# A change to a kernel

A Trainium2 kernel in raw Bass. Each change is traced through the code before it is run; then its result is given, and at the end why.

## The inputs

From the reference program:

~~~python
D_MODEL = 1024
BATCH = 1
SEQ = 256
DEPTH = 1
HEAD_DIM = 64
DSA_GROUPS = ((128, 1), (512, 4), (2048, 16))
DSA_HEADS_PER_GROUP = 4
DSA_HEADS = DSA_HEADS_PER_GROUP * len(DSA_GROUPS)
MOBA_HEADS = 8
MOBA_BLOCK = 256
MOBA_TOPK = 3
MOBA_Q_CHUNK = 64
D_FF = ((8 * D_MODEL // 3 + 127) // 128) * 128
DSA_WIDTH = DSA_HEADS * HEAD_DIM
MOBA_WIDTH = MOBA_HEADS * HEAD_DIM
DSA_OUT = DSA_HEADS_PER_GROUP * HEAD_DIM
IN_WIDTH = 3 * DSA_WIDTH + 3 * MOBA_WIDTH + 2 * D_MODEL
EPS = 1e-6
NEG = -1e30
f32 = jnp.float32
DEPTH_2 = 2
N_Q_A = 16
N_KV_A = 2
GROUP_A = N_Q_A // N_KV_A
WINDOW = 128
BLOCK = 128
N_H_B = 16
ROT_DIM = HEAD_DIM // 4
ROPE_THETA = 500000.0
D_FF_2 = -(-8 * D_MODEL // (3 * 256)) * 256
N_MIXERS = 2
N_A = (DEPTH_2 + 1) // 2
N_B = DEPTH_2 // 2
QKV_A = (N_Q_A + 2 * N_KV_A) * HEAD_DIM
QKV_B = 3 * N_H_B * HEAD_DIM
_drawn_inputs = setup_inputs
def setup_inputs(seed=0):
    out = dict(first_inputs(seed))
    for name, value in second_inputs(seed + 1).items():
        if name != "x":
            out[name + "_2"] = value
    return out
def setup_inputs(seed=0):
    import zlib
    import numpy as np
    out = dict(_drawn_inputs(seed))
    spreads = {}
    factors = {'norm_ffn1': 5.695,
     'norm_mix': 6.612,
     'norm_ffn2': 7.26,
     'norm_final': 2.768,
     'ada_b_2': 3.764,
     'norm1_g_2': 4.204,
     'q_norm_a_2': 8.0,
     'k_norm_a_2': 8.0,
     'sinks_a_2': 32.297,
     'norm2_g_2': 6.08}
    for name, (base, spread) in spreads.items():
        noise = np.random.default_rng([zlib.crc32(name.encode()), seed]).standard_normal(out[name].shape)
        drawn = base * np.exp(spread * noise) if base else spread * noise
        out[name] = __import__('jax').numpy.asarray(drawn.astype(out[name].dtype))
    for name, factor in factors.items():
        out[name] = (out[name] * factor).astype(out[name].dtype)
    return out
~~~

## The kernel

This version passes the check below. Parts that the changes do not touch are left out, as marked.

~~~python
from contextlib import ExitStack
import numpy as np
import concourse.bass as bass
from concourse import mybir
F32 = mybir.dt.float32
F32R = mybir.dt.float32r
I32 = mybir.dt.int32
ALU = mybir.AluOpType
ACT = mybir.ActivationFunctionType
AX = mybir.AxisListType
P = 128
T = 256
D = 1024
C = D // P
# ... lines 15 to 18 left out
RING = 3
UNIT = 2048
FFN_UNITS = 3 * PAIRS
SEG = 384
ADA = 1024
ADA_N = 6 * D // ADA
# ... lines 25 to 31 left out
BASE, TOTAL = {}, 0
for _name, _n in STAGES:
    BASE[_name] = TOTAL
    TOTAL += _n
H_BASE, _t = {}, 0
for _name, _n in [("norm0", 8), ("norm1", 8), ("y1", 6), ("merged", 8), ("norm2", 8), ("norm4", 8),
                  ("y2", 8), ("norm5", 8), ("norm6", 8), ("y3", 8), ("norm7", 8)]:
    H_BASE[_name] = _t
# ... lines 40 to 46 left out
C_IDENT, C_ONES, C_BLOCK, C_ROT, C_TRI, C_INVF, C_EPS = 0, 128, 256, 384, 512, 640, 641
# ... lines 48 to 50 left out
def constants():
# ... lines 52 to 66 left out
    dist = np.concatenate([p[:, None] - p[None], 128 + p[:, None] - np.arange(256)[None]], 1).astype(np.float32)
# ... lines 68 to 79 left out
def attention_jobs_1():
    jobs = []
    sa, sb = slopes(12), slopes(8)
    for i in range(4):
        segs = [(h // 2, 6 + h // 2, 12 + h // 2, head_rows(h), head_rows(h), head_rows(h), 1 + g, -8.0 * sa[h])
                for g, h in enumerate((i, 4 + i, 8 + i))]
        jobs.append((True, segs, i // 2))
    for m in range(4):
        segs = [(18 + m, 22 + m, 26 + m, head_rows(h), head_rows(h), head_rows(h), 0, -8.0 * sb[h])
                for h in (2 * m, 2 * m + 1)]
        jobs.append((False, segs, 18 + m))
# ... lines 91 to 98 stand in the diff
        segs = []
        for h in (2 * m, 2 * m + 1):
            kv = h // 8
            segs.append((m, K_DUP + kv, 9, head_rows(h), slice(kv * HD, kv * HD + HD), head_rows(h), 0, 1.0))
        jobs.append((False, segs, m))
    return jobs
def program(nc, inp, out):
    with ExitStack() as ctx:
        def sb(name, shape, dt=F32):
            return ctx.enter_context(nc.sbuf_tensor(name, shape, dt))
        def sem(name):
            return ctx.enter_context(nc.semaphore(name))
# ... lines 111 to 114 left out
        h_hi_t = sb("h_hi_t", [P, C, T], F32R)
        h_lo_t = sb("h_lo_t", [P, C, T], F32R)
# ... lines 117 to 129 left out
        def overlay(name, first, shape, dt=F32):
            return nc.alloc_sbuf_tensor_at(name, shape, dt, offset=at + 4 * first)
        qkv = overlay("qkv", 0, [P, 46, T])
        soft = overlay("soft", 46 * T, [P, 3, 3, SEG])
        probT = overlay("probT", 46 * T + 9 * SEG, [P, 3, SEG])
# ... lines 135 to 149 left out
        ps = ctx.enter_context(nc.psum_tensor("ps", [P, 8, 512], F32))
        ident, ones = const[:, C_IDENT:C_IDENT + P], const[:, C_ONES:C_ONES + P]
# ... lines 152 to 156 left out
        def dist(i):
            return const[:, C_DIST + i * SEG:C_DIST + (i + 1) * SEG]
        w_loaded = [sem(f"w_loaded{i}") for i in range(RING)]
        ada_loaded = [sem(f"ada_loaded{i}") for i in range(3)]
        hi_ready, lo_ready, unit_done = sem("hi_ready"), sem("lo_ready"), sem("unit_done")
        ada_used = sem("ada_used")
        const_in, dist_in, x_loaded, vec_loaded, mask2_in = sem("const_in"), sem("dist_in"), sem("x_loaded"), sem("vec_loaded"), sem("mask2_in")
        cond_in, sinks_in, pos_in = sem("cond_in"), sem("sinks_in"), sem("pos_in")
        vec_ps, vec_ready, cond_ready = sem("vec_ps"), sem("vec_ready"), sem("cond_ready")
        x_ps, x_new = sem("x_ps"), sem("x_new")
        sq_ready, ss_done, std_ready = sem("sq_ready"), sem("ss_done"), sem("std_ready")
        rstd_ready, t_ready = sem("rstd_ready"), sem("t_ready")
        h_hi, h_lo = sem("h_hi"), sem("h_lo")
        silu_done, hid_done, hidhi_done, hidlo_done = (sem("silu_done"), sem("hid_done"), sem("hidhi_done"),
                                                       sem("hidlo_done"))
        acc_done = sem("acc_done")
# ... lines 173 to 178 stand in the diff
        qk_rot, qk_sin, qk_cos, qk_done, k_dup = (sem("qk_rot"), sem("qk_sin"), sem("qk_cos"), sem("qk_done"),
                                                  sem("k_dup"))
        rope_v, rope_s, rope_a = sem("rope_v"), sem("rope_s"), sem("rope_a")
        out_ps, out_ready, stored = sem("out_ps"), sem("out_ready"), sem("stored")
        A = [{n: sem(f"at{k}_{n}") for n in ("scores", "moved", "max", "nmax", "exp", "sink", "esink", "sum", "rcp",
                                             "probs", "turned", "copied", "pv", "out")} for k in (1, 2)]
        S = {n: sem(f"st_{n}") for n in ("z", "zm", "abs", "e", "ln", "sp", "c", "ex", "a", "pv", "out")}
# ... lines 186 to 189 left out
        def ffn_gate(f, p):
            u0 = BASE[f"ffn{f}"]
            return u0 if isinstance(p, int) and p == 0 else p * 3 + (u0 - 1)
        def ffn_down(f, p):
            u0 = BASE[f"ffn{f}"]
            return u0 + FFN_UNITS - 1 if isinstance(p, int) and p == PAIRS - 1 else p * 3 + (u0 + 4)
        def ffn_slots(f, first):
            u0 = BASE[f"ffn{f}"]
# ... lines 198 to 201 left out
        def _(sp):
            sp.dma_start(x_in[:, :, :], inp["x"].rearrange("(t p) d -> p t d", p=P)).then_inc(x_loaded, 16)
            def load(u, slot, src):
                if isinstance(u, int):
                    wait(sp, lo_ready, u - RING + 1)
# ... lines 207 to 279 left out
        def _(act):
# ... lines 281 to 295 left out
            def hi(u, slot, base=None):
                if isinstance(u, int):
                    if u >= TOTAL:
                        return
                    act.wait_ge(w_loaded[slot], 16 * (u // RING + 1))
                    wait(act, unit_done, u - RING + 1)
                else:
                    i, per, first = base
                    act.wait_ge(w_loaded[slot], i * (16 * per // RING) + 16 * (first // RING + 1))
                    act.wait_ge(unit_done, u - (RING - 1))
                act.activation(w_hi[:, slot, :], raw[:, slot, :], ACT.Copy).then_inc(hi_ready, 1)
            def ffn(f):
                def pair(p, par, loop=None):
                    first = loop is None and p == 0
# ... lines 310 to 338 left out
            def norm(n, shift=None, in_place=False, squared=0, then=None):
# ... lines 340 to 342 left out
                act.activation(std[:, :], ps[:, 0, 0:T], ACT.Sqrt, bias=eps, scale=1.0 / D).then_inc(std_ready, 1)
# ... lines 344 to 346 left out
                for c in range(C):
                    act.wait_ge(t_ready, t0 + c + 1)
                    if shift is None:
                        act.activation(h_hi_t[:, c, :], tmp[:, c, :], ACT.Copy).then_inc(h_hi, 1)
                    else:
                        act.activation(h_hi_t[:, c, :], tmp[:, c, :], ACT.Identity, bias=shift[:, c:c + 1]) \
                            .then_inc(h_hi, 1)
                if then is not None:
                    hi(then + RING, then % RING)
# ... lines 356 to 368 stand in the diff
                def exps(j):
                    joint, segs, _ = jobs[j]
                    n = len(segs)
                    b = j % 3
                    act.wait_ge(a["nmax"], j + 1)
                    if joint:
                        act.activation(soft[:, b, 0:n, 0:P], soft[:, b, 0:n, 0:P], ACT.Exp, bias=stat[:, b, 4:5],
                                       scale=0.125, accum_out=stat[:, b, 8:9])
                        act.activation(soft[:, b, 0:n, P:SEG], soft[:, b, 0:n, P:SEG], ACT.Exp, bias=stat[:, b, 6:7],
                                       scale=0.125, accum_out=stat[:, b, 10:11]).then_inc(a["exp"], 1)
                        return
                    if k == 1:
                        act.wait_ge(a["sink"], j + 1)
                        act.activation(stat[:, b, 12:16], stat[:, b, 12:16], ACT.Exp)
                    for s in range(n):
                        act.activation(soft[:, b, s, 0:P], soft[:, b, s, 0:P], ACT.Exp, bias=stat[:, b, 4 + s:5 + s],
                                       scale=0.125, accum_out=stat[:, b, 8 + s:9 + s])
                        i = act.activation(soft[:, b, s, P:SEG], soft[:, b, s, P:SEG], ACT.Exp,
                                           bias=stat[:, b, 6 + s:7 + s], scale=0.125,
                                           accum_out=stat[:, b, 10 + s:11 + s])
                    i.then_inc(a["exp"], 1)
                def copy_probs(j):
# ... lines 391 to 411 stand in the diff
                    if j >= 2:
                        act.wait_ge(S["c"], j - 1)
# ... lines 414 to 421 left out
                def copy_y(j):
                    act.wait_ge(S["pv"], j + 1)
                    for s in range(2):
                        i = act.activation(qkv[head_rows(s), j, :], ps[head_rows(s), 5, s * T:(s + 1) * T], ACT.Copy)
                    i.then_inc(S["out"], 1)
                def step(t):
                    if t < 8:
                        log_sum(t)
                    if 0 <= t - 3 < 8:
                        copy_y(t - 3)
                for n in range(12):
# ... lines 433 to 436 left out
                    act.wait_ge(unit_done, u + 1)
                    first = 8 * (n % 3) + 2 * (n // 3)
# ... lines 439 to 455 left out
            def qk_norm():
                act.wait_ge(proj_out, 23 + 5)
                for a, b in QK_GROUPS:
                    act.activation(qk_sq[:, a:b, :], qkv[:, a:b, :], ACT.Square).then_inc(qk_sq_ready, 1)
# ... lines 460 to 478 left out
            for u in range(RING):
                hi(u, u)
            norm(0, squared=4)
            ffn(0)
# ... lines 483 to 506 stand in the diff
            norm(3, in_place=True)
            norm(4, shift=mod[:, 0, 0:8], then=BASE["qkv_a"] - 1)
            sincos()
# ... lines 510 to 516 stand in the diff
            ffn(2)
            norm(6, shift=mod[:, 1, 0:8], then=BASE["qkv_b"] - 1)
            stick()
# ... lines 520 to 523 left out
        def _(dve):
            V = nc.vector
            def lo(u, slot):
                if isinstance(u, int):
                    if u >= TOTAL:
                        return
                dve.wait_ge(hi_ready, u + 1)
                V.tensor_tensor(w_lo[:, slot, :], raw[:, slot, :], w_hi[:, slot, :].bitcast(F32), ALU.subtract) \
                    .then_inc(lo_ready, 1)
            def ada(n, slot, j, k, layer_start=False, loop=None):
                if loop is None:
                    dve.wait_ge(ada_loaded[slot], 16 * (n // 3 + 1))
                else:
                    i, first = loop
                    dve.wait_ge(ada_loaded[slot], i * 32 + 16 * (first // 3 + 1))
                acc = ada_acc[:, j * ADA:(j + 1) * ADA]
                col = cond[:, k:k + 1] if isinstance(k, int) else cond[:, bass.ds(k, 1)]
                if layer_start:
                    V.tensor_scalar(acc, ada_raw[:, slot, :], col, None, ALU.mult).then_inc(ada_used, 1)
                else:
                    dve.wait_ge(ada_used, n - (ADA_N - 1))
                    V.scalar_tensor_tensor(acc, ada_raw[:, slot, :], col, acc, ALU.mult, ALU.add).then_inc(ada_used, 1)
            def ffn(f):
                def pair(p, par, ada_first=None, loop=None):
                    first = loop is None and p == 0
# ... lines 549 to 559 left out
                    if ada_first is not None:
                        for s in range(ADA_PER):
# ... lines 562 to 565 left out
                            else:
                                ada(loop[0] * 6 + n0, n0 % 3, m % ADA_N, loop[0] + m // ADA_N,
                                    loop=(loop[0], n0))
# ... lines 569 to 602 left out
            def gated_add(c, bank, gate):
                V.scalar_tensor_tensor(xT[:, c, :], ps[:, bank, (c % 2) * T:(c % 2 + 1) * T], gate, xT[:, c, :],
                                       ALU.mult, ALU.add).then_inc(x_new, 1)
            def norm(n, gain, shift=None, in_place=False, then=None):
# ... lines 607 to 620 left out
                for c in range(C):
                    if c + 2 < C:
                        scaled(c + 2)
                    dve.wait_ge(h_hi, H_BASE[f"norm{n}"] + c + 1)
                    V.scalar_tensor_tensor(h_lo_t[:, c, :], tmp[:, c, :], 0.0 if shift is None else shift[:, c:c + 1],
                                           h_hi_t[:, c, :].bitcast(F32), ALU.add, ALU.subtract).then_inc(h_lo, 1)
                if then is not None:
                    lo(then + RING, then % RING)
# ... lines 629 to 635 stand in the diff
                part = slice(MOD_TILES * j, MOD_TILES * (j + 1))
                dve.wait_ge(mod_ps, 3 * layer + j + 1)
                V.tensor_reduce(mod[:, layer, part], ps[:, bank:bank + 4, :].rearrange("p b (t n) -> p (b t) n", t=4),
# ... lines 639 to 641 left out
                V.tensor_tensor(mod[:, layer, part], mod[:, layer, part], bias, ALU.add).then_inc(mod_done, 1)
            def gains(layer, which, gain):
                dve.wait_ge(mod_done, 3 * layer + 2 * which + 1)
# ... lines 645 to 657 stand in the diff
                    joint, segs, _ = jobs[j]
                    n, b = len(segs), j % 3
# ... lines 660 to 666 stand in the diff
                    if joint:
                        V.tensor_reduce(stat[:, b, 0:1], soft[:, b, 0:n, 0:P], AX.XY, ALU.max)
                        V.tensor_reduce(stat[:, b, 2:3], soft[:, b, 0:n, P:SEG], AX.XY, ALU.max).then_inc(a["max"], 1)
                        dve.wait_ge(a["max"], j + 1)
                        V.tensor_scalar(stat[:, b, 4:7:2], stat[:, b, 0:3:2], -0.125, None, ALU.mult) \
# ... lines 672 to 674 left out
                    V.tensor_reduce(stat[:, b, 2:4], soft[:, b, 0:2, P:SEG], AX.X, ALU.max).then_inc(a["max"], 1)
# ... lines 676 to 685 left out
                    V.tensor_scalar(stat[:, b, 4:8], stat[:, b, 0:4], -1.0, None, ALU.mult).then_inc(a["nmax"], 1)
# ... lines 687 to 690 left out
                def back(j):
                    joint, segs, _ = jobs[j]
                    n, b = len(segs), j % 3
                    dve.wait_ge(a["exp"], j + 1)
                    step = 2 if joint else 1
# ... lines 696 to 699 left out
                    V.reciprocal(stat[:, b, 0:4:step], stat[:, b, 8:12:step]).then_inc(a["rcp"], 1)
                    dve.wait_ge(a["rcp"], j + 1)
                    if joint:
                        V.tensor_scalar(soft[:, b, 0:n, 0:P], soft[:, b, 0:n, 0:P], stat[:, b, 0:1], None, ALU.mult)
                        V.tensor_scalar(soft[:, b, 0:n, P:SEG], soft[:, b, 0:n, P:SEG], stat[:, b, 2:3], None,
                                        ALU.mult).then_inc(a["probs"], 1)
                        return
                    for s in range(n):
                        V.tensor_scalar(soft[:, b, s, 0:P], soft[:, b, s, 0:P], stat[:, b, s:s + 1], None, ALU.mult)
# ... lines 709 to 731 stand in the diff
                c2 = float(np.float32(TWO_PI - c1))
                c2 = float(np.frombuffer((np.frombuffer(np.float32(c2).tobytes(), np.uint32) & np.uint32(0xFFFFF000))
                                         .tobytes(), np.float32)[0])
                c3 = float(TWO_PI - c1 - c2)
                dve.wait_ge(pos_in, 16)
                count = [0]
                def chain(i):
                    count[0] += 1
                    i.then_inc(rope_v, 1)
                    dve.wait_ge(rope_v, count[0])
# ... lines 742 to 754 left out
                V.tensor_scalar(rope[:, 5, :], rope[:, 3, :], -1.0, None, ALU.mult).then_inc(rope_s, 1)
# ... lines 756 to 759 left out
            def qk_norm():
# ... lines 761 to 769 left out
                for g, (a, b) in enumerate(QK_GROUPS):
# ... lines 771 to 776 left out
                    V.tensor_tensor(qkv[:, t, :], qkv[:, t, :], cos, ALU.mult).then_inc(qk_cos, 1)
                    dve.wait_ge(qk_sin, g + 1)
                    dve.wait_ge(qk_cos, g + 1)
                    V.tensor_tensor(qkv[:, t, :], qkv[:, t, :], qk_sq[:, t, :], ALU.add).then_inc(qk_done, 1)
            def stick():
                mask = dist(1)
                def masked(j):
                    dve.wait_ge(S["z"], j + 1)
                    wait(dve, S["pv"], j - 3)
# ... lines 786 to 793 left out
                def exponent(j):
                    dve.wait_ge(S["c"], j + 1)
                    V.tensor_tensor(z_buf[:, j % 4], z_buf[:, j % 4], ps[:, 3:5, 0:SEG], ALU.subtract) \
                        .then_inc(S["ex"], 1)
                def step(t):
                    if 0 <= t - 2 < 8:
                        exponent(t - 2)
                    if 0 <= t - 1 < 8:
# ... lines 802 to 819 stand in the diff
                        dve.wait_ge(h_hi, H_BASE["y3"] + c + 1)
                        V.tensor_tensor(h_lo_t[:, c, :], qkv[:, c, :], h_hi_t[:, c, :].bitcast(F32), ALU.subtract) \
                            .then_inc(h_lo, 1)
# ... lines 823 to 828 left out
            for u in range(RING):
                lo(u, u)
            dve.wait_ge(vec_ready, 2)
            dve.wait_ge(cond_ready, 1)
            norm(0, vec_t[:, 0:8])
            ffn(0)
# ... lines 835 to 861 stand in the diff
                V.tensor_tensor(xT[:, 2 * j:2 * j + 2, :], xT[:, 2 * j:2 * j + 2, :],
                                ps[:, j, :].rearrange("p (c n) -> p c n", c=2), ALU.add).then_inc(x_new, 1)
                if j < 3:
                    lo(u + RING, u % RING)
# ... lines 866 to 874 left out
            for j in range(5):
                u = BASE["qkv_a"] + j
                lo(u + RING, u % RING)
            dve.wait_ge(vt_done, 6)
            V.tensor_copy(qkv[:, 9, :], ps[:, 5, 0:T]).then_inc(v_ready, 1)
# ... lines 880 to 886 stand in the diff
                dve.wait_ge(unit_done, u + 1)
                for c in (2 * j, 2 * j + 1):
                    gated_add(c, j, mod[:, 0, 16 + c:17 + c])
                if j < 3:
                    lo(u + RING, u % RING)
# ... lines 892 to 898 left out
            for j in range(4):
                u = BASE["wo_b"] + j
                dve.wait_ge(unit_done, u + 1)
# ... lines 902 to 915 left out
        def _(pe):
            TE = nc.tensor
            def three(dst, slot, cols, x_hi, x_lo, start, last):
                wh, wl = w_hi[:, slot, cols], w_lo[:, slot, cols]
                TE.matmul(dst, wh, x_hi, start=start, stop=False, skip_group_check=True)
                TE.matmul(dst, wh, x_lo, start=False, stop=False, skip_group_check=True)
                return TE.matmul(dst, wl, x_hi, start=False, stop=last, skip_group_check=True)
            def pair_unit(u, slot, bank, h_base=None):
                pe.wait_ge(lo_ready, u + 1)
                for c in range(C):
                    if h_base is not None:
                        pe.wait_ge(h_lo, h_base + c + 1)
                    for m in range(2):
                        i = three(ps[:, bank, m * T:(m + 1) * T], slot, slice(c * T + m * P, c * T + m * P + P),
                                  h_hi_t[:, c, :], h_lo_t[:, c, :], c == 0 and m == 0, c == C - 1)
                i.then_inc(unit_done, 1)
            def rows_unit(u, slot, bank, x_hi, x_lo, first, last):
                pe.wait_ge(lo_ready, u + 1)
                for k in range(2):
                    for n in range(C):
                        i = three(ps[:, bank + n // 2, (n % 2) * T:(n % 2 + 1) * T], slot,
                                  slice(k * D + n * P, k * D + n * P + P), x_hi(k), x_lo(k),
                                  first and k == 0 and n % 2 == 0, last and k == 1)
                i.then_inc(unit_done, 1)
            def ffn(f, h_base):
# ... lines 941 to 944 left out
                def pair(p, par, loop=False):
                    first = not loop and p == 0
# ... lines 947 to 967 left out
                for b in range(4):
# ... lines 969 to 973 left out
                    i.then_inc(acc_done if b < 3 else unit_done, 1)
# ... lines 975 to 980 left out
            def values(tiles, bank):
                for k in range(0, len(tiles), 2):
                    for e, t in enumerate(tiles[k:k + 2]):
                        for jt in range(2):
                            m = TE.transpose(ps[:, bank + k // 2, e * T + jt * P:e * T + jt * P + P],
                                             qkv[:, t, jt * P:(jt + 1) * P], ident)
                    m.then_inc(vt_done, 1)
            def mod_part(layer, j, bank=4):
# ... lines 989 to 992 left out
                for t in range(MOD_TILES):
                    n = MOD_TILES * j + t
                    m = TE.transpose(ps[:, bank + t // 4, (t % 4) * P:(t % 4 + 1) * P],
                                     ada_acc[:, n * P:(n + 1) * P], ident)
                m.then_inc(mod_ps, 1)
# ... lines 998 to 1009 stand in the diff
                    pe.wait_ge(a["probs"], j + 1)
# ... lines 1011 to 1038 stand in the diff
                    wait(pe, S["zm"], j)
                    for s in range(2):
                        r = head_rows(s)
                        TE.matmul(ps[:, 1 + s, 0:T], qkv[r, 8 + j, 0:P], qkv[r, j, :], start=True, stop=True,
                                  skip_group_check=True)
                        m = TE.matmul(ps[:, 1 + s, T:SEG], qkv[r, 8 + j, P:T], qkv[r, j, P:T], start=True, stop=True,
                                      skip_group_check=True)
# ... lines 1046 to 1055 left out
                def pv(j):
                    pe.wait_ge(S["a"], j + 1)
                    pe.wait_ge(v_ready, 6 + j // 2 + 1)
                    wait(pe, S["out"], j)
                    for s in range(2):
                        TE.matmul(ps[:, 5, s * T:(s + 1) * T], qkv[:, 16 + j, 0:P], z_buf[:, j % 4, s, 0:T],
                                  start=(s == 0), stop=False, skip_group_check=True)
                        m = TE.matmul(ps[:, 5, s * T + P:(s + 1) * T], qkv[:, 16 + j, P:T], z_buf[:, j % 4, s, T:SEG],
                                      start=False, stop=True, skip_group_check=True)
                    m.then_inc(S["pv"], 1)
# ... lines 1066 to 1069 left out
                def step(t):
                    if t < 8:
                        z(t)
                    if 0 <= t - 1 < 8:
                        c(t - 1)
                    if 0 <= t - 3 < 8:
                        pv(t - 3)
                for n in range(12):
# ... lines 1078 to 1080 left out
                    if n >= 2:
                        pe.wait_ge(proj_out, 28 + n - 1)
# ... lines 1083 to 1099 left out
            TE.transpose(ps[:, 4, 0:66], vec_in[0:66, 0, :], ident[0:66, 0:66])
            TE.transpose(ps[:, 4, P:P + 96], vec_in[0:96, 1, :], ident[0:96, 0:96]).then_inc(vec_ps, 1)
            norm(0)
            ffn(0, H_BASE["norm0"])
            norm(1)
# ... lines 1105 to 1129 stand in the diff
                if j < 3:
                    mod_part(0, j)
            norm(2)
            ffn(1, H_BASE["norm2"])
# ... lines 1134 to 1138 left out
            pe.wait_ge(proj_out, 23 + 5)
# ... lines 1140 to 1147 left out
            for g, (a, b) in enumerate(QK_GROUPS):
                pe.wait_ge(qk_normed, g + 1)
                for c in range(a, b):
                    m = TE.matmul(ps[:, c // 2, (c % 2) * T:(c % 2 + 1) * T], rot, qkv[:, c, :],
# ... lines 1152 to 1159 stand in the diff
            norm(5)
            ffn(2, H_BASE["norm5"])
            pe.wait_ge(mod_sum, 4)
# ... lines 1163 to 1192 left out
    for name, src in (("wqkv_a", "wqkv_a_2"), ("wo_a", "wo_a_2"), ("wqkv_b", "wqkv_b_2"), ("wo_b", "wo_b_2")):
        arrays[name] = arr(src, 0)
    for i in range(2):
        for name, src in (("ada_w", "ada_w_2"), ("norm1", "norm1_g_2"), ("norm2", "norm2_g_2"), ("w_gate", "w_gate_2"),
                          ("w_up", "w_up_2"), ("w_down", "w_down_2")):
# ... lines 1198 to 1206 left out
~~~

## The check

Each version is built for the chip and then run in the instruction-level simulator with its race detector on. The run must end, and the outputs must be finite and agree with the reference within bounds. A version can fail by a data race, a semaphore race, a deadlock, NaN or inf, wrong values, a read of memory that it has not written, or a refusal by the build. The simulator fills memory that was never written with NaN and refuses most reads of bytes that still belong to an earlier tile.

## Change 1, to the kernel above

~~~diff
--- before.py
+++ after.py
@@ -91,8 +91,13 @@
     return jobs
 STICK_AFTER = [2, 4, 5, 7, 8, 10, 11]
 STREAM_BANKS = (0, 7)
+W_IN_BANKS = [0, 1, 2] * 3 + [0, 1] + [0] * 11 + [2]
+DSA_FIRST = 10
+SCORES, TURNED, PV = 2, 5, 1
 QK_GROUPS = [(0, 4), (4, 8), (8, 9)]
 K_DUP = 33
+def y_tile(n, c):
+    return c + 2 if n == 6 and c >= 4 else c
 def attention_jobs_2():
     jobs = []
     for m in range(8):
@@ -173,6 +178,7 @@
         proj_out = sem("proj_out")
         vt_done, v_ready = sem("vt_done"), sem("v_ready")
         mod_ps, mod_sum, mod_done, modg_done = sem("mod_ps"), sem("mod_sum"), sem("mod_done"), sem("modg_done")
+        up_done = sem("up_done")
         gates_ready, merge_a, merge_b, merge_m = sem("gates_ready"), sem("merge_a"), sem("merge_b"), sem("merge_m")
         qk_sq_ready, qk_ss, qk_std, qk_rstd, qk_normed = (sem("qk_sq_ready"), sem("qk_ss"), sem("qk_std"),
                                                           sem("qk_rstd"), sem("qk_normed"))
@@ -356,13 +362,12 @@
             def split_hi(name, src, n, s, count):
                 act.wait_ge(s, count)
                 for c in range(n):
-                    act.activation(h_hi_t[:, c, :], src(c), ACT.Copy).then_inc(h_hi, 1)
-            done_pairs = [0]
-            def copy_out(stage, j, bank, slot=None):
+                    act.activation(h_hi_t[:, y_tile(n, c), :], src(c), ACT.Copy).then_inc(h_hi, 1)
+            def copy_out(stage, j, bank, function=ACT.Copy):
                 u = BASE[stage] + j
                 act.wait_ge(unit_done, u + 1)
                 act.activation(qkv[:, 2 * j:2 * j + 2, :], ps[:, bank, :].rearrange("p (c n) -> p c n", c=2),
-                               ACT.Copy).then_inc(proj_out, 1)
+                               function).then_inc(proj_out, 1)
                 hi(u + RING, u % RING)
             def attention(k, jobs):
                 a = A[k]
@@ -391,21 +396,25 @@
                     n = len(jobs[j][1])
                     act.wait_ge(a["turned"], j + 1)
                     wait(act, a["pv"], j)
-                    act.activation(probT[:, 0:n, :], ps[:, 3:3 + n, 0:SEG], ACT.Copy).then_inc(a["copied"], 1)
+                    act.activation(probT[:, 0:n, :], ps[:, TURNED:TURNED + n, 0:SEG], ACT.Copy) \
+                        .then_inc(a["copied"], 1)
                 def copy_y(j):
                     joint, segs, dst = jobs[j]
                     act.wait_ge(a["pv"], j + 1)
                     for s in range(1 if joint else len(segs)):
                         src_rows, rows_ = segs[s][4], segs[s][5]
-                        i = act.activation(qkv[rows_, dst, :], ps[src_rows, 6 + s, 0:T], ACT.Copy)
+                        i = act.activation(qkv[rows_, dst, :], ps[src_rows, PV, s * T:(s + 1) * T], ACT.Copy)
                     i.then_inc(a["out"], 1)
-                for step in range(len(jobs) + 3):
-                    if step >= 3:
-                        copy_y(step - 3)
-                    if step < len(jobs):
-                        exps(step)
-                    if 0 <= step - 2 < len(jobs):
-                        copy_probs(step - 2)
+                def step(t):
+                    if k == 1 and t >= 3:
+                        copy_y(t - 3)
+                    if t < len(jobs):
+                        exps(t)
+                    if 0 <= t - 2 < len(jobs):
+                        copy_probs(t - 2)
+                    if k == 0 and t >= 3:
+                        copy_y(t - 3)
+                return step
             def stick():
                 def log_sum(j):
                     act.wait_ge(S["zm"], j + 1)
@@ -483,24 +492,31 @@
             norm(1, then=BASE["w_in"] - 1)
             for j in range(3):
                 copy_out("w_in", j, j)
-            with act.Fori(0, 3) as i:
-                for s in range(6):
+            with act.Fori(0, 2) as i:
+                for s in range(3):
                     u0 = BASE["w_in"] + 3 + s
-                    act.wait_ge(unit_done, i * 6 + (u0 + 1))
-                    act.activation(qkv[:, bass.ds(i * 12 + (2 * (3 + s)), 2), :],
-                                   ps[:, s % 3, :].rearrange("p (c n) -> p c n", c=2), ACT.Copy).then_inc(proj_out, 1)
-                    hi(i * 6 + (u0 + RING), u0 % RING, (i, 6, u0 + RING))
-            for j in range(21, 23):
-                copy_out("w_in", j, j % 3)
-            attention(0, attention_jobs_1())
-            act.wait_ge(proj_out, 23)
-            act.activation(qkv[:, 30:46, :], qkv[:, 30:46, :], ACT.Sigmoid).then_inc(gates_ready, 1)
-            split_hi("y1", lambda c: qkv[:, c if c < 2 else 16 + c, :], 6, A[0]["out"], 8)
-            for j in range(3):
+                    act.wait_ge(unit_done, i * 3 + (u0 + 1))
+                    act.activation(qkv[:, bass.ds(i * 6 + (2 * (3 + s)), 2), :],
+                                   ps[:, s, :].rearrange("p (c n) -> p c n", c=2), ACT.Copy).then_inc(proj_out, 1)
+                    hi(i * 3 + (u0 + RING), u0 % RING, (i, 3, u0 + RING))
+            step = attention(0, attention_jobs_1())
+            for n in range(9, 23):
+                u = BASE["w_in"] + n
+                if n == 22:
+                    act.wait_ge(unit_done, u + 1)
+                    split_hi("y1", lambda c: qkv[:, c if c < 2 else 16 + c, :], 6, A[0]["out"], 8)
+                copy_out("w_in", n, W_IN_BANKS[n], ACT.Sigmoid if n >= 18 else ACT.Copy)
+                if DSA_FIRST <= n < DSA_FIRST + 11:
+                    step(n - DSA_FIRST)
+                if n == 18:
+                    act.wait_ge(proj_out, 18)
+                    act.activation(qkv[:, 30:36, :], qkv[:, 30:36, :], ACT.Sigmoid).then_inc(gates_ready, 1)
+            for j in range(2):
                 hi(BASE["w_up"] + j + RING, (BASE["w_up"] + j) % RING)
             for c in range(C):
                 act.wait_ge(merge_m, c // 2 + 1)
                 act.activation(h_hi_t[:, c, :], qkv[:, 30 + c, :], ACT.Copy).then_inc(h_hi, 1)
+            hi(BASE["w_up"] + 2 + RING, (BASE["w_up"] + 2) % RING)
             project("w_out", 2)
             norm(2, squared=4, then=BASE["ffn1"] - 1)
             ffn(1)
@@ -510,7 +526,9 @@
             for j in range(5):
                 copy_out("qkv_a", j, j)
             qk_norm()
-            attention(1, attention_jobs_2())
+            step = attention(1, attention_jobs_2())
+            for t in range(8 + 3):
+                step(t)
             split_hi("y2", lambda c: qkv[:, c, :], 8, A[1]["out"], 8)
             project("wo_a", 5)
             norm(5, shift=mod[:, 0, 24:32], squared=4, then=BASE["ffn2"] - 1)
@@ -629,7 +647,8 @@
             def split_lo(name, src, n):
                 for c in range(n):
                     dve.wait_ge(h_hi, H_BASE[name] + c + 1)
-                    V.tensor_tensor(h_lo_t[:, c, :], src(c), h_hi_t[:, c, :].bitcast(F32), ALU.subtract) \
+                    h = y_tile(n, c)
+                    V.tensor_tensor(h_lo_t[:, h, :], src(c), h_hi_t[:, h, :].bitcast(F32), ALU.subtract) \
                         .then_inc(h_lo, 1)
             def mod_part(layer, j):
                 bank = 0 if (layer, j) == (1, 0) else 4
@@ -645,13 +664,10 @@
                 scale = mod[:, layer, 8 + 24 * which:16 + 24 * which]
                 V.scalar_tensor_tensor(mod_g[:, layer, which, :], scale, 1.0, gain, ALU.add, ALU.mult) \
                     .then_inc(modg_done, 1)
-            def values(first_count, tiles):
-                for k in range(len(tiles) // 2 + len(tiles) % 2):
-                    two = tiles[2 * k:2 * k + 2]
-                    dve.wait_ge(vt_done, first_count + k + 1)
-                    V.tensor_copy(qkv[:, two[0]:two[0] + len(two), :],
-                                  ps[:, k, 0:T * len(two)].rearrange("p (c n) -> p c n", c=len(two))) \
-                        .then_inc(v_ready, 1)
+            def turned_values(count, tile, bank):
+                dve.wait_ge(vt_done, count + 1)
+                V.tensor_copy(qkv[:, tile:tile + 2, :], ps[:, bank, :].rearrange("p (c n) -> p c n", c=2)) \
+                    .then_inc(v_ready, 1)
             def attention(k, jobs):
                 a = A[k]
                 def front(j):
@@ -660,7 +676,8 @@
                     dve.wait_ge(a["scores"], j + 1)
                     wait(dve, a["turned"], j - 2)
                     for s in range(n):
-                        i = V.scalar_tensor_tensor(soft[:, b, s, :], dist(segs[s][6]), segs[s][7], ps[:, s, 0:SEG],
+                        i = V.scalar_tensor_tensor(soft[:, b, s, :], dist(segs[s][6]), segs[s][7],
+                                                   ps[:, SCORES + s, 0:SEG],
                                                    ALU.mult, ALU.add)
                     i.then_inc(a["moved"], 1)
                     dve.wait_ge(a["moved"], j + 1)
@@ -709,23 +726,38 @@
                         i = V.tensor_scalar(soft[:, b, s, P:SEG], soft[:, b, s, P:SEG], stat[:, b, 2 + s:3 + s], None,
                                             ALU.mult)
                     i.then_inc(a["probs"], 1)
-                for step in range(len(jobs) + 1):
-                    if step < len(jobs):
-                        front(step)
-                    if step >= 1:
-                        back(step - 1)
+                return front, back
             def merge():
+                def gated(b, first, bank, s):
+                    g = qkv[:, first + 2 * b:first + 2 * b + 2, :]
+                    V.tensor_tensor(g, g, ps[:, bank + b, :].rearrange("p (c n) -> p c n", c=2), ALU.mult) \
+                        .then_inc(s, 1)
+                def parts(b):
+                    for c in (2 * b, 2 * b + 1):
+                        dve.wait_ge(h_hi, H_BASE["merged"] + c + 1)
+                        V.tensor_tensor(h_lo_t[:, c, :], qkv[:, 30 + c, :], h_hi_t[:, c, :].bitcast(F32),
+                                        ALU.subtract).then_inc(h_lo, 1)
                 dve.wait_ge(gates_ready, 1)
-                dve.wait_ge(unit_done, BASE["w_up"] + 3)
+                dve.wait_ge(proj_out, 23)
+                dve.wait_ge(unit_done, BASE["w_up"] + 1)
                 for b in range(4):
-                    for first, bank, s in ((30, 0, merge_a), (38, 4, merge_b)):
-                        g = qkv[:, first + 2 * b:first + 2 * b + 2, :]
-                        V.tensor_tensor(g, g, ps[:, bank + b, :].rearrange("p (c n) -> p c n", c=2), ALU.mult) \
-                            .then_inc(s, 1)
+                    gated(b, 30, 4, merge_a)
+                for j in range(2):
+                    lo(BASE["w_up"] + j + RING, (BASE["w_up"] + j) % RING)
+                for b in range(4):
+                    if b < 3:
+                        dve.wait_ge(up_done, b + 1)
+                    else:
+                        dve.wait_ge(unit_done, BASE["w_up"] + 3)
+                    gated(b, 38, 0, merge_b)
                     dve.wait_ge(merge_a, b + 1)
                     dve.wait_ge(merge_b, b + 1)
                     V.tensor_tensor(qkv[:, 30 + 2 * b:32 + 2 * b, :], qkv[:, 30 + 2 * b:32 + 2 * b, :],
                                     qkv[:, 38 + 2 * b:40 + 2 * b, :], ALU.add).then_inc(merge_m, 1)
+                    if b >= 1:
+                        parts(b - 1)
+                parts(3)
+                lo(BASE["w_up"] + 2 + RING, (BASE["w_up"] + 2) % RING)
             def angles():
                 magic = 1.5 * 2.0 ** 23
                 c1 = 6.28125
@@ -802,18 +834,14 @@
                         softplus(t - 1)
                     if t < 8:
                         masked(t)
-                def copy_v(g):
-                    dve.wait_ge(vt_done, 6 + g + 1)
-                    V.tensor_copy(qkv[:, 16 + 2 * g:18 + 2 * g, :],
-                                  ps[:, 6, :].rearrange("p (c n) -> p c n", c=2)).then_inc(v_ready, 1)
                 for n in range(12):
                     u = BASE["qkv_b"] + n
                     if n in STICK_AFTER:
                         step(STICK_AFTER.index(n))
                     lo(u + RING, u % RING)
                     if n in (4, 7, 10):
-                        copy_v(n // 3 - 1)
-                copy_v(3)
+                        turned_values(6 + n // 3 - 1, 16 + 2 * (n // 3 - 1), 6)
+                turned_values(6 + 3, 22, 6)
                 for t in range(len(STICK_AFTER), 11):
                     step(t)
                     for c in (range(t - 2) if t == len(STICK_AFTER) else (t - 3,)):
@@ -835,27 +863,30 @@
             norm(1, vec_t[:, 8:16], then=BASE["w_in"] - 1)
             for j in range(3):
                 lo(BASE["w_in"] + j + RING, (BASE["w_in"] + j) % RING)
-            with dve.Fori(0, 3) as i:
-                for s in range(6):
-                    u0 = BASE["w_in"] + 3 + s
-                    lo(i * 6 + (u0 + RING), u0 % RING)
-                    ada(i * 6 + (30 + s), (30 + s) % 3, s, i + 5, loop=(i, 30 + s))
-            for j in range(21, 23):
-                lo(BASE["w_in"] + j + RING, (BASE["w_in"] + j) % RING)
-            values(0, [12, 13, 14, 15, 16, 17])
-            values_b = [26, 27, 28, 29]
-            for k in range(2):
-                dve.wait_ge(vt_done, 3 + k + 1)
-                V.tensor_copy(qkv[:, values_b[2 * k]:values_b[2 * k] + 2, :],
-                              ps[:, 3 + k, :].rearrange("p (c n) -> p c n", c=2)).then_inc(v_ready, 1)
+                for m in (30 + 2 * j, 31 + 2 * j):
+                    ada(m, m % 3, m % ADA_N, m // ADA_N)
+            with dve.Fori(0, 2) as i:
+                for s in range(3):
+                    lo(i * 3 + (BASE["w_in"] + 3 + s + RING), (BASE["w_in"] + s) % RING)
+                    for e in range(2):
+                        m = 36 + 2 * s + e
+                        ada(i * 6 + m, m % 3, m % ADA_N, i + m // ADA_N, loop=(i, m))
             dve.wait_ge(dist_in, 16)
-            attention(0, attention_jobs_1())
+            front, back = attention(0, attention_jobs_1())
+            for n in range(9, 23):
+                t = n - DSA_FIRST
+                if 1 <= t <= 8:
+                    back(t - 1)
+                if 0 <= t < 8:
+                    front(t)
+                lo(BASE["w_in"] + n + RING, (BASE["w_in"] + n) % RING)
+                if n == 9:
+                    for k in range(3):
+                        turned_values(k, 12 + 2 * k, 5 + k)
+                if n in (15, 16):
+                    turned_values(n - 12, 2 * n - 4, SCORES + 2)
             split_lo("y1", lambda c: qkv[:, c if c < 2 else 16 + c, :], 6)
-            for j in range(2):
-                lo(BASE["w_up"] + j + RING, (BASE["w_up"] + j) % RING)
             merge()
-            lo(BASE["w_up"] + 2 + RING, (BASE["w_up"] + 2) % RING)
-            split_lo("merged", lambda c: qkv[:, 30 + c, :], 8)
             for j in range(4):
                 u = BASE["w_out"] + j
                 dve.wait_ge(unit_done, u + 1)
@@ -880,7 +911,12 @@
             qk_norm()
             dve.wait_ge(sinks_in, 16)
             dve.wait_ge(mask2_in, 16)
-            attention(1, attention_jobs_2())
+            front, back = attention(1, attention_jobs_2())
+            for t in range(8 + 1):
+                if t < 8:
+                    front(t)
+                if t >= 1:
+                    back(t - 1)
             split_lo("y2", lambda c: qkv[:, c, :], 8)
             for j in range(4):
                 u = BASE["wo_a"] + j
@@ -998,12 +1034,14 @@
             def attention(k, jobs):
                 a = A[k]
                 def scores(j):
+                    if k == 0:
+                        pe.wait_ge(proj_out, 9 if j < 4 else 9 + j)
                     wait(pe, a["moved"], j)
                     for s, (q, kt, _, rows_, _, _, _, _) in enumerate(jobs[j][1]):
-                        TE.matmul(ps[:, s, 0:P], qkv[rows_, q, 0:P], qkv[rows_, kt, 0:P], start=True, stop=True,
+                        TE.matmul(ps[:, SCORES + s, 0:P], qkv[rows_, q, 0:P], qkv[rows_, kt, 0:P], start=True, stop=True,
                                   skip_group_check=True)
-                        m = TE.matmul(ps[:, s, P:SEG], qkv[rows_, q, P:T], qkv[rows_, kt, :], start=True, stop=True,
-                                      skip_group_check=True)
+                        m = TE.matmul(ps[:, SCORES + s, P:SEG], qkv[rows_, q, P:T], qkv[rows_, kt, :], start=True,
+                                      stop=True, skip_group_check=True)
                     m.then_inc(a["scores"], 1)
                 def turn(j):
                     b = j % 3
@@ -1011,28 +1049,29 @@
                     wait(pe, a["copied"], j)
                     for s in range(len(jobs[j][1])):
                         for blk in range(3):
-                            m = TE.transpose(ps[:, 3 + s, blk * P:(blk + 1) * P], soft[:, b, s, blk * P:(blk + 1) * P],
-                                             ident)
+                            m = TE.transpose(ps[:, TURNED + s, blk * P:(blk + 1) * P],
+                                             soft[:, b, s, blk * P:(blk + 1) * P], ident)
                     m.then_inc(a["turned"], 1)
                 def pv(j):
                     joint, segs, _ = jobs[j]
+                    pe.wait_ge(v_ready, 6 if k == 1 else 3 if j < 4 else 5)
                     pe.wait_ge(a["copied"], j + 1)
                     wait(pe, a["out"], j)
                     for s, seg in enumerate(segs):
-                        bank = 6 if joint else 6 + s
-                        v = seg[2]
-                        TE.matmul(ps[:, bank, 0:T], qkv[:, v, 0:P], probT[:, s, 0:T],
-                                  start=(s == 0 or not joint), stop=False, skip_group_check=True)
-                        m = TE.matmul(ps[:, bank, P:T], qkv[:, v, P:T], probT[:, s, T:SEG], start=False,
+                        at_, v = 0 if joint else s * T, seg[2]
+                        TE.matmul(ps[:, PV, at_:at_ + T], qkv[:, v, 0:P], probT[:, s, 0:T],
+                                  start=(s == 0), stop=False, skip_group_check=True)
+                        m = TE.matmul(ps[:, PV, at_ + P:at_ + T], qkv[:, v, P:T], probT[:, s, T:SEG], start=False,
                                       stop=(s == len(segs) - 1 or not joint), skip_group_check=True)
                     m.then_inc(a["pv"], 1)
-                for step in range(len(jobs) + 3):
-                    if step < len(jobs):
-                        scores(step)
-                    if step >= 3:
-                        pv(step - 3)
-                    if 0 <= step - 2 < len(jobs):
-                        turn(step - 2)
+                def step(t):
+                    if t < len(jobs):
+                        scores(t)
+                    if 0 <= t - 3 < len(jobs):
+                        pv(t - 3)
+                    if 0 <= t - 2 < len(jobs):
+                        turn(t - 2)
+                return step
             def stick():
                 def z(j):
                     pe.wait_ge(proj_out, 28 + 3 * (j // 2) + 2)
@@ -1105,25 +1144,49 @@
             for j in range(3):
                 u = BASE["w_in"] + j
                 pair_unit(u, u % RING, j, H_BASE["norm1"] if j == 0 else None)
-            with pe.Fori(0, 3) as i:
-                for s in range(6):
+            with pe.Fori(0, 2) as i:
+                for s in range(3):
                     u0 = BASE["w_in"] + 3 + s
-                    pe.wait_ge(proj_out, i * 6 + (s + 1))
-                    pair_unit(i * 6 + u0, u0 % RING, s % 3)
-            for j in range(21, 23):
-                u = BASE["w_in"] + j
-                pe.wait_ge(proj_out, j - 2)
-                pair_unit(u, u % RING, j % 3)
-            pe.wait_ge(proj_out, 23)
-            values([12, 13, 14, 15, 16, 17, 26, 27, 28, 29], 0)
-            pe.wait_ge(v_ready, 5)
-            attention(0, attention_jobs_1())
-            pe.wait_ge(h_lo, H_BASE["y1"] + 6)
+                    pe.wait_ge(proj_out, i * 3 + (s + 1))
+                    pair_unit(i * 3 + u0, u0 % RING, s)
+            step = attention(0, attention_jobs_1())
+            for n in range(9, 23):
+                u = BASE["w_in"] + n
+                before = max(m for m in range(n) if W_IN_BANKS[m] == W_IN_BANKS[n])
+                pe.wait_ge(proj_out, before + 1)
+                if n == 22:
+                    pe.wait_ge(A[0]["moved"], 8)
+                pair_unit(u, u % RING, W_IN_BANKS[n])
+                if DSA_FIRST <= n < DSA_FIRST + 11:
+                    step(n - DSA_FIRST)
+                if n == 9:
+                    pe.wait_ge(proj_out, 9)
+                    values([12, 13, 14, 15, 16, 17], 5)
+                if n in (15, 16):
+                    pe.wait_ge(proj_out, n - 1)
+                    if n == 16:
+                        pe.wait_ge(v_ready, 4)
+                    values([2 * n - 4, 2 * n - 3], SCORES + 2)
+                if n == 10:
+                    pe.wait_ge(v_ready, 3)
             for j in range(3):
                 u = BASE["w_up"] + j
                 first = (0, 2, 4)[j]
-                rows_unit(u, u % RING, 0 if j == 0 else 4, lambda k: h_hi_t[:, first + k, :],
-                          lambda k: h_lo_t[:, first + k, :], j < 2, j != 1)
+                pe.wait_ge(h_lo, H_BASE["y1"] + first + 2)
+                if j == 1:
+                    pe.wait_ge(proj_out, 23)
+                if j < 2:
+                    rows_unit(u, u % RING, 4 if j == 0 else 0, lambda k: h_hi_t[:, first + k, :],
+                              lambda k: h_lo_t[:, first + k, :], True, j == 0)
+                    continue
+                pe.wait_ge(lo_ready, u + 1)
+                for b in range(4):
+                    for k in range(2):
+                        for n in (2 * b, 2 * b + 1):
+                            i = three(ps[:, b, (n % 2) * T:(n % 2 + 1) * T], u % RING,
+                                      slice(k * D + n * P, k * D + n * P + P), h_hi_t[:, y_tile(6, first + k), :],
+                                      h_lo_t[:, y_tile(6, first + k), :], False, k == 1)
+                    i.then_inc(up_done if b < 3 else unit_done, 1)
             for j in range(4):
                 u = BASE["w_out"] + j
                 pair_unit(u, u % RING, j, H_BASE["merged"] if j == 0 else None)
@@ -1152,8 +1215,9 @@
                                   start=True, stop=True, skip_group_check=True)
                 m.then_inc(qk_rot, 1)
             pe.wait_ge(k_dup, 1)
-            pe.wait_ge(v_ready, 6)
-            attention(1, attention_jobs_2())
+            step = attention(1, attention_jobs_2())
+            for t in range(8 + 3):
+                step(t)
             for j in range(4):
                 u = BASE["wo_a"] + j
                 pair_unit(u, u % RING, j, H_BASE["y2"] if j == 0 else None)
~~~

### Trace

1. Hunks in order.
- Constants: `W_IN_BANKS` (9+2+11+1 = 23 entries), `DSA_FIRST` 10, `SCORES` 2, `TURNED` 5, `PV` 1, and `y_tile`, which sends y1 chunks 4, 5 to tiles 6, 7.
- Semaphore `up_done`.
- ACT: `split_hi` uses `y_tile`; `copy_out` takes a function; `attention` returns `step`; turned banks 5..7, PV bank 1.
- ACT main: Fori(0, 2) of 3 units, then n = 9..22 with attention steps inside, sigmoid on copies from n = 18, y1 split before copy 22.
- DVE: `split_lo`, `turned_values`, scores from banks 2.., `front`/`back` returned, `merge` rewritten (w_up parts in banks 4..7 and 0..3), stick uses `turned_values`.
- DVE main: ada two per unit for 30..47, interleaved attention.
- PE: the matching schedule, `pv` in one bank, w_up by bank with `up_done`.

2. Counts. ACT copies 3 + 6 + 14 = 23, so the old `proj_out` 23 and 23+5 hold. `v_ready` gives 3 (n = 9) + 1 + 1 = 5, then 6 from `vt_done` 6. Stick's `turned_values(6 + n // 3 - 1, ...)` waits 7, 8, 9, then 10, which equals the removed `copy_v`.

3. Fori trips. PE waits `i * 3 + (s + 1)` before unit 3+3i+s in bank s. At i=0, s=0 it waits 1 (copy 0); at i=1, s=2 it waits 6 (copy 5). Each is the previous user of that bank. In `hi`, per = 3 gives i*16 per slot, one load per trip; `unit_done` is u-2. DVE's slot `(BASE + s) % RING` equals that of +6. All agree.

4. Ada. The unrolled part takes m = 30..35, k = 5; the loop takes m = 36..41 plus 6i, k = i+6, j = m % 6. `ada_loaded` adds 32 per trip, two loads per slot. Totals are 48, as before. Question: can the loader keep up, since DVE now asks for two chunks per weight unit? If the ada loads shared the SP queue with weights in the old one-per-unit order, chunk 37 might stand behind a weight load that waits on a later `lo`, and that would be a cycle. The loader's lines are left out (207 to 279), so this remains open and cannot be counted as a finding.

5. Deadlock across PE, ACT and DVE, middle trip n = 14, t = 4.
- PE: `proj_out` 14 (copy 13), unit 14 (lo from DVE's n = 11), scores(4) with `moved` 4, pv(1) with `copied` 2 from ACT's t = 3, turn(2) with `probs` 3 from DVE's back(2) at t = 3.
- ACT: copy 14, exps(4) needs front(4), copy_probs(2) needs turn(2) and pv(1), copy_y(1) needs pv(1).
- DVE: back(3) needs exps(3) at n = 13, front(4) needs scores(4).

Each wait points to an earlier point or to this trip's producer, which itself waits on nothing later. Last trips: t = 10 at n = 20 holds pv(7) and copy_y(7). PE's unit 22 waits `moved` 8, produced by DVE at n = 17. No cycle.

6. Bank 1. Unit 10 writes it after copy 7 (`before` = 7, wait 8). pv(0) comes at n = 13; PE has by then passed n = 12's wait of 12, so copy 10 is out. `wait(pe, a["out"], j)` orders later pv groups.

7. PV of two segments in one bank. Segment 0 has `start=(s == 0)`, clearing the bank's bits on all four quadrants, since M is 128. Segment 1 has start False in columns T..2T: bits clear, so it overwrites, then columns T+P..2T accumulate. The Trainium skill's PSUM page, on accumulation, allows exactly this: first_mm only on the first matmul, later groups in disjoint columns. For joint jobs all three sum at offset 0. `copy_y` reads `s * T`. The sums are right.

8. Banks 2..7. scores(0) waits `proj_out` 9, covering bank 2's unit 8. Values at n = 9 use banks 5..7; PE waits `v_ready` 3 at n = 10, ahead of turn(0) at n = 12. Values at n = 15 use bank 4: its last score is scores(3), and scores(4) at n = 14 already waited `moved` 4. At n = 16 `v_ready` 4 protects its reuse. MOBA scores touch only 2 and 3.

9. Data for MOBA. scores(4+m) waits 13+m; q tile 18+m and k tile 22+m come at most from unit 12. Tiles 26, 27 are unit 13 and the wait is 14; tiles 28, 29 are unit 14 and the wait is 15. pv(4) waits `v_ready` 5, supplied by DVE at n = 16, while pv(4) stands at n = 17. The values are there in time.

10. Gates. Units 15..17 fill tiles 30..35; `proj_out` 18 precedes the sigmoid over 30:36. Units 18..22 are sigmoided on copy, and DVE waits both `gates_ready` and 23. Every gate tile is covered exactly once.

11. y1 split. ACT waits `unit_done` of unit 22 before overwriting norm1's `h_hi_t`, so PE has finished reading both halves. `split_lo` follows `h_hi`. PE waits `h_lo` +2, +4, +6 for tiles (0,1), (2,3), (6,7), matching `y_tile`.

12. w_up banks. Unit 0 writes 4..7: turned data was copied, since pv(7) waited `copied` 8, and bank 4 was read by `v_ready` 5. Unit 1 writes 0..3: copies 21 and 22 by `proj_out` 23, PV by `out` 8 behind `h_lo`, bank 3 by `moved` 8. Unit 2 accumulates with start False, one bank at a time. DVE reads bank b after `up_done` b+1 while PE writes b+1, a different bank.

13. Does the merged split overwrite y1 parts still being read? Tiles 0..3 are rewritten after `merge_m` 1, 2, which follow `up_done` 1, behind unit 1 in PE order; the TensorE page says matmuls start and complete in program order. Tiles 4, 5 have no reader. Tiles 6, 7 wait for `merge_m` 4, which waits `unit_done` w_up+3. w_out's first matmul into bank 0 waits `h_lo` merged+1, issued after gated(0) and gated(1).

14. Rings there. ACT runs hi w_up+3, +4, then merged, then +5; DVE runs lo in the same order. w_out 0 needs only lo +3. w_out 2 needs +5, after parts(3), which depends on no w_out unit. No cycle.

15. Layer two. PE drops its `v_ready` 6 before attention, yet turn(0) writes bank 5, which DVE read for tile 9. turn(0) waits `probs` 1, a later DVE instruction than that copy, and the VectorE queue is strict FIFO, so it is ordered. pv waits 6. Scores in 2, 3 follow `k_dup`, whose producer is left out. `done_pairs` and DVE's `values` are gone; no printed line still uses them.

16. Weighing. No printed line shows a fault. The riskiest new access is the rewriting of `h_hi_t` tiles 6, 7 by the merged split while w_up unit 2 reads them; `dve.wait_ge(unit_done, BASE["w_up"] + 3)` before `merge_m` 4 closes it. The chief residue is the unseen ada loader, where a deadlock is possible. The forecast is a pass.

Verdict before the run: it passes the check (chance of passing: 80 in 100).

### Result

The version passed the check.

## Why change 1 passed

A near version failed with a data race:

~~~text
RaceCondition: Single-core race (core 0)
WRITE(h_hi_t) without proper synchronization with prior op READ(h_hi_t) which is PE instruction #3020, but this WRITE is only synchronized with PE instructions through #3014.
Prior Instruction I-5833 :  PE Matmult out=[dt.float32@ps_set+1792:[[4096, 128], [1, 256]]] in=[dt.float32r@h_hi_t_set+1024:[[2048, 128], [1, 256]], dt.float32r@w_lo_set+2944:[[6144, 128], [1, 128]]] start_tensor_calc=False stop_tensor_calc=False tile_size=(128, 128) tile_position=(0, 0) 
[cut]
~~~

From that version to this one:

~~~diff
--- before.py
+++ after.py
@@ -97,4 +97,6 @@
 QK_GROUPS = [(0, 4), (4, 8), (8, 9)]
 K_DUP = 33
+def y_tile(n, c):
+    return c + 2 if n == 6 and c >= 4 else c
 def attention_jobs_2():
     jobs = []
@@ -361,5 +363,5 @@
                 act.wait_ge(s, count)
                 for c in range(n):
-                    act.activation(h_hi_t[:, c, :], src(c), ACT.Copy).then_inc(h_hi, 1)
+                    act.activation(h_hi_t[:, y_tile(n, c), :], src(c), ACT.Copy).then_inc(h_hi, 1)
             def copy_out(stage, j, bank, function=ACT.Copy):
                 u = BASE[stage] + j
@@ -646,5 +648,6 @@
                 for c in range(n):
                     dve.wait_ge(h_hi, H_BASE[name] + c + 1)
-                    V.tensor_tensor(h_lo_t[:, c, :], src(c), h_hi_t[:, c, :].bitcast(F32), ALU.subtract) \
+                    h = y_tile(n, c)
+                    V.tensor_tensor(h_lo_t[:, h, :], src(c), h_hi_t[:, h, :].bitcast(F32), ALU.subtract) \
                         .then_inc(h_lo, 1)
             def mod_part(layer, j):
@@ -1182,6 +1185,6 @@
                         for n in (2 * b, 2 * b + 1):
                             i = three(ps[:, b, (n % 2) * T:(n % 2 + 1) * T], u % RING,
-                                      slice(k * D + n * P, k * D + n * P + P), h_hi_t[:, first + k, :],
-                                      h_lo_t[:, first + k, :], False, k == 1)
+                                      slice(k * D + n * P, k * D + n * P + P), h_hi_t[:, y_tile(6, first + k), :],
+                                      h_lo_t[:, y_tile(6, first + k), :], False, k == 1)
                     i.then_inc(up_done if b < 3 else unit_done, 1)
             for j in range(4):
~~~

The riskiest place is the merged split, which rewrites `h_hi_t` while the third w_up unit still reads y1. ACT writes tile c after `merge_m` reaches `c // 2 + 1`, so tiles 4 and 5 need only `merge_m` 3, reached through `up_done` 3. That leaves the unit's bank 3 work still to run.

In the near version y1 chunks 4 and 5 lay in tiles 4 and 5. The message fits exactly. `h_hi_t_set+1024` is tile 4, since 4 × 256 = 1024. `ps_set+1792` is bank 3, second half, since 1536 + 256 = 1792. The write was ordered only through PE #3014, likely the last matmul counted by `up_done` 3. Read #3020 is then the sixth matmul of b = 3, the `wl` times `x_hi` one of n = 7, k = 0.

`return c + 2 if n == 6 and c >= 4 else c` moves those chunks to tiles 6 and 7, and `split_hi`, `split_lo` and the PE reads all follow it. Tiles 6 and 7 are rewritten after `merge_m` 4, which DVE raises only after `dve.wait_ge(unit_done, BASE["w_up"] + 3)`. Nothing reads y1 from tiles 4 and 5. The deciding rule, that an overwrite must be synchronized with the last read, is the message's; the wait comes from the code.

On a chip. No chip run of this version is shown, and a pass in the simulator leaves that open.

The trace in hindsight. The forecast was right. Step 13 decided it, with the pair the near version raced on: "Tiles 6, 7 wait for `merge_m` 4, which waits `unit_done` w_up+3." Step 11 had matched the y1 waits to `y_tile`. Step 4 left the ada loader open because its lines are left out; the run ended, so the deadlock feared there does not occur in the simulator. Step 15 left the producer of `k_dup` unseen, and the pass reports no race there either.

To carry over. When a buffer is refilled tile by tile behind a consumer that now signals bank by bank, check for each tile that the signal gating its rewrite comes after the last matmul reading it, since every bank's pass rereads the same operand tiles.
